# A change to a kernel

A Trainium2 kernel in raw Bass. Each change is traced through the code before it is run; then its result is given, and at the end why.

## The inputs

From the reference program:

~~~python
D_MODEL = 2048
BATCH = 1
SEQ = 512
DEPTH = 1
NSA_HEADS = 16
NSA_GROUPS = 4
NSA_HPG = NSA_HEADS // NSA_GROUPS
NSA_DIM = 64
NSA_WIDTH = NSA_HEADS * NSA_DIM
KV_WIDTH = NSA_GROUPS * NSA_DIM
N_KV_STREAMS = 6
CMP_BLOCK = 32
CMP_STRIDE = 16
CMP_HIDDEN = 256
SEL_BLOCK = 64
SEL_TOPK = 16
WINDOW = 512
QUERY_BLOCK = 128
SGU_GROUPS = 8
SGU_GROUP_DIM = 128
SGU_WIDTH = SGU_GROUPS * SGU_GROUP_DIM
SGU_CHUNK = 128
N_BRANCHES = 2
MEM_TOKENS = 256
MEM_HEADS = 4
MEM_DIM = 128
MEM_WIDTH = MEM_HEADS * MEM_DIM
FFN_HIDDEN = (8 * D_MODEL + 3 * 256 - 1) // (3 * 256) * 256
NORM_EPS = 1e-6
MASK_VALUE = -1e30
FORCED_SCORE = 1e6
IN_SPLITS = (NSA_WIDTH, N_KV_STREAMS * KV_WIDTH, NSA_HEADS * 3, SGU_WIDTH, SGU_WIDTH, N_BRANCHES * D_MODEL)
IN_WIDTH = sum(IN_SPLITS)
kernel_name = "hybrid_nsa_sgu_gated_block"
~~~

The reference program's inputs, by name, type and shape:

~~~text
x: float32 [1, 512, 2048]
mem: float32 [1, 256, 2048]
norm_mix_g: float32 [1, 2048]
w_in: float32 [1, 2048, 8752]
cmp_pe_k: float32 [1, 32, 64]
cmp_k_w1: float32 [1, 2048, 256]
cmp_k_b1: float32 [1, 256]
cmp_k_w2: float32 [1, 256, 64]
cmp_pe_v: float32 [1, 32, 64]
cmp_v_w1: float32 [1, 2048, 256]
cmp_v_b1: float32 [1, 256]
cmp_v_w2: float32 [1, 256, 64]
sgu_ln_g: float32 [1, 1024]
sgu_ln_b: float32 [1, 1024]
sgu_ws: float32 [1, 8, 128, 128]
sgu_b: float32 [1, 8, 128]
w_proj_a: float32 [1, 1024, 2048]
w_proj_b: float32 [1, 1024, 2048]
w_mix_out: float32 [1, 2048, 2048]
norm_cross_g: float32 [1, 2048]
norm_mem_g: float32 [1, 2048]
w_mq: float32 [1, 2048, 512]
w_mkv: float32 [1, 2048, 1024]
w_mo: float32 [1, 512, 2048]
norm_ffn_g: float32 [1, 2048]
w_ffn_in: float32 [1, 2048, 11264]
w_ffn_out: float32 [1, 5632, 2048]
norm_final_g: float32 [2048]
~~~

## The kernel

This version passes the check below. Parts that the changes do not touch are left out, as marked.

~~~python
import concourse.bass as bass
from concourse import mybir
from contextlib import ExitStack
F32 = mybir.dt.float32
F32R = mybir.dt.float32r
BF16 = mybir.dt.bfloat16
ACT = mybir.ActivationFunctionType
ALU = mybir.AluOpType
AX = mybir.AxisListType
P = 128
T = 512
TC = T // P
D = 2048
DK = D // P
MEM = 256
MC = MEM // P
HEADS, GROUPS, HD = 16, 4, 64
# ... lines 18 to 21 left out
SG = 8
MH = 4
# ... lines 24 to 28 left out
KIB = 1024
# ... lines 30 to 35 left out
class Phase:
    def __init__(self, prev, panels, quarters=4, groups=1, dmas=1):
# ... lines 38 to 54 left out
    def group(self, i, u):
        return self.group0 + self.ng * (2 * i + u)
    def at(self, p):
        return p // 2, p % 2
# ... lines 59 to 72 left out
    at, left, spent = [], list(range(tiles)), 0
    for step, cost in enumerate(costs):
# ... lines 75 to 84 left out
    ph, prev = {}, None
# ... lines 86 to 95 left out
def build(nc, x, mem, norm_mix_g, w_in, cmp_pe_k, cmp_k_w1, cmp_k_b1, cmp_k_w2, cmp_pe_v, cmp_v_w1,
# ... lines 97 to 99 left out
    PH = plan()
    ds = bass.ds
    with ExitStack() as ctx:
        def sem(name):
            return ctx.enter_context(nc.semaphore(name))
        base = (nc.sbuf_base + 63) // 64 * 64
        A = base + 32 * KIB
        B = A + 64 * KIB
        B2 = B + 32 * KIB
        C = B + 64 * KIB
        K = C + 40 * KIB
        def at(name, shape, dt, offset):
            return nc.alloc_sbuf_tensor_at(name, shape, dt, offset=offset)
# ... lines 113 to 115 left out
        act_hi = at("act_hi", [P, DK, T], F32R, A)
        act_lo = at("act_lo", [P, DK, T], F32R, A + 32 * KIB)
        x_rows = at("x_rows", [P, TC, D], F32, B)
        junk = at("junk", [P, D], F32, B2)
        small_rows = at("small_rows", [116, P], F32, C)
        kv_src = at("kv_src", [P, 2, GROUPS, T], F32, B2)
        blocks = [at(f"blocks_{s}", [P, 16, GROUPS, NCMP], F32, B2 + (16 + 8 * s) * KIB) for s in range(2)]
        w1 = [at(f"w1_{s}", [P, 16, CMP_HID], F32, B + 16 * KIB * s) for s in range(2)]
        hid_t = [at(f"hid_t_{s}", [P, 2, GROUPS * NCMP], F32, C + (16 + s) * KIB) for s in range(2)]
        vt = at("vt", [P, 2, T], F32, B2)
        gate_t = at("gate_t", [48, T], F32, B2 + 4 * KIB)
        q_t = at("q_t", [P, 8, T], F32, C)
        v_kv = at("v_kv", [P, 2, TC, 256], F32, C + 16 * KIB)
        k_t = at("k_t", [HD, 2, GROUPS, T], F32, C + 24 * KIB)
        qs = at("qs", [HD, HPG, T], F32, B)
# ... lines 131 to 133 left out
        o_parts = at("o_parts", [P, 2, 2, 3, HD], F32, B + 24 * KIB)
# ... lines 135 to 137 left out
        ws_rows = at("ws_rows", [P, SG, P], F32, B)
# ... lines 139 to 147 left out
        ws_t = at("ws_t", [P, SG, P], F32, C + 32 * KIB)
        rows_bc = at("rows_bc", [P, 2, 3, P], F32, C + 36 * KIB)
        gate_in = at("gate_in", [P, 2, 2, T], F32, C)
# ... lines 151 to 153 left out
        mem_rows = at("mem_rows", [P, MC, D], F32, C + 20 * KIB)
        x_cols = at("x_cols", [P, 2, TC, P], F32, C + 36 * KIB)
        mem_cols = at("mem_cols", [P, 2, MC, P], F32, C + 8 * KIB)
        xt = at("xt", [P, DK, T], F32, B)
        sq = at("sq", [P, 2, T], F32, C)
        sumsq = at("sumsq", [P, T], F32, C + 4 * KIB)
        rms_bc = at("rms_bc", [P, T], F32, C + 6 * KIB)
# ... lines 161 to 176 left out
        gated = at("gated", [P, T], F32, C + 32 * KIB)
# ... lines 178 to 184 left out
        def const(name, shape, dt=F32):
            size = mybir.dt.size(dt)
            for n in shape[1:]:
                size *= n
            t = at(name, shape, dt, spot[0])
            spot[0] += (size + 31) // 32 * 32
            return t
        ident = const("ident", [P, P])
# ... lines 193 to 196 left out
        valid = const("valid", [P, 1])
        eps = const("eps", [P, 1])
        cols = const("cols", [P, 116])
        ss = const("ss", [P, TC])
        rstd = const("rstd", [P, TC])
        bn = const("bn", [P, TC, 2, 6])
        mv_stat = const("mv_stat", [P, TC, 2])
        ln_rstd = const("ln_rstd", [P, TC])
        ln_shift = const("ln_shift", [P, TC])
        gates = const("gates", [P, TC, 48])
        kc_t = const("kc_t", [HD, GROUPS * NCMP])
        vc = const("vc", [NCMP, GROUPS, HD])
        vcg = const("vcg", [NCMP, HD])
        w2 = const("w2", [P, 2, 2, HD])
        neg_max = const("neg_max", [P, 4])
        den = const("den", [P, 2, 6])
        coef = const("coef", [P, 2, 6])
        assert spot[0] <= nc.sbuf_usable_end, spot[0]
        G_MIX, G_CROSS, G_MEM, G_FFN, G_FINAL, PE_K, PE_V, B1_K, B1_V = 0, 16, 32, 48, 64, 80, 96, 112, 114
        bank = [ctx.enter_context(nc.psum_tensor(f"bank{b}", [P, T], F32)) for b in range(8)]
# ... lines 217 to 221 left out
        banks_read = sem("banks_read")
# ... lines 223 to 239 left out
        ws_masked = sem("ws_masked")
        ws_turned = sem("ws_turned")
        ws_ready = sem("ws_ready")
# ... lines 243 to 257 left out
        kv_turned = sem("kv_turned")
        kv_rows_done = sem("kv_rows_done")
# ... lines 260 to 271 left out
        gates_open = sem("gates_open")
# ... lines 273 to 286 left out
        gates_landed = [sem("gates_landed0"), sem("gates_landed1")]
# ... lines 288 to 291 left out
        mem_landed = sem("mem_landed")
# ... lines 293 to 304 left out
        norm_inv = sem("norm_inv")
        xg_done = sem("xg_done")
        xg_hi = sem("xg_hi")
        xg_lo = sem("xg_lo")
        mvt_turned = sem("mvt_turned")
        mv_ready = sem("mv_ready")
# ... lines 311 to 317 left out
        m_pv = sem("m_pv")
        mo_hi_done = sem("mo_hi_done")
# ... lines 320 to 326 stand in the diff
        y_done = sem("y_done")
        y_turned = sem("y_turned")
# ... lines 329 to 331 left out
        def wait(eng, s, value):
            if not isinstance(value, int) or value > 0:
                eng.wait_ge(s, value)
        def runs(eng, n, body, peel=False):
            if peel:
                body(0)
            if n - peel > 0:
                with eng.Fori(1 if peel else 0, n) as i:
                    body(i)
# ... lines 341 to 346 left out
        GATE_TILES = 8 * DK
        HEAD_START = 3 * 3 * T
# ... lines 349 to 356 stand in the diff
        wo_v = w_mix_out[0].rearrange("(k p) n -> p k n", p=P)
        mq_v = w_mq[0].rearrange("(k p) n -> p k n", p=P)
# ... lines 359 to 365 left out
        def _(sp):
            def panel(ph, i, u, parts):
                s = ph.slot(u)
                wait(sp, split_done, ph.quarter(i, u) - ph.nq)
                for k0, k1, src in parts:
                    sp.dma_start(raw[:, s, k0:k1, 0:src.shape[2]], src).then_inc(raw_landed[s], 16)
# ... lines 372 to 376 left out
            for c in range(0, TC, 2):
                sp.dma_start(x_rows[:, c], x_v[:, c]).then_inc(x_landed[c], 16)
            columns(PH["c"], w_in_v, C_KV, peel=True)
            sp.wait_ge(turned, DK)
            for s, w in enumerate((cmp_k_w1, cmp_v_w1)):
                sp.dma_start(w1[s][:], w[0].rearrange("(k p) n -> p k n", p=P)).then_inc(w1_landed, 16)
# ... lines 383 to 389 left out
            ph = PH["ab"]
            def ab(i):
# ... lines 392 to 405 stand in the diff
                for u in range(2):
                    n = i * 2 + u
                    panel(ph, i, u, [(0, 16, wo_v[:, :, ds(n * P, P)])])
                    wait(sp, quarters_done, ph.quarter(i, u) - ph.nq)
                    sp.dma_start(x_cols[:, u], x_v[:, :, ds(n * P, P)]).then_inc(xcol_landed[u], 16)
            runs(sp, ph.n // 2, wo, peel=True)
            columns(PH["mk"], mkv_v, 0)
# ... lines 413 to 415 left out
            def mo(i):
                for u in range(2):
                    panel(ph, i, u, [(4 * j, 4 * j + 4, mo_v[:, :, ds((i * 2 + u) * 512 + j * P, P)]) for j in range(4)])
# ... lines 419 to 428 left out
            for c in range(TC):
                sp.wait_ge(y_done, c + 1)
                sp.dma_start(out_v[:, c], y_rows[:, c]).then_inc(stored, 16)
            sp.wait_ge(stored, 16 * TC)
        @block.tensor
        def _(pe):
# ... lines 435 to 446 left out
            def group(ph, i, u, hi, lo, n=T, m=P, extra=None, ready=None):
                g = ph.group(i, u)
                b = (ph.group0 + u) % 2
                wait(pe, banks_read, g - 1)
                dst = bank[b][0:m, 0:n]
                for q in range(ph.nq):
                    if extra and q == ph.nq - 1:
                        extra(dst)
                    if ready:
                        pe.wait_ge(ready[0], ready[1] + 4 * q + 4)
                    quarter(ph, i, u, q, dst, hi, lo, q == 0, q == ph.nq - 1, 4 * q, m)
# ... lines 458 to 495 left out
            for g in range(GROUPS):
                for hh in range(2):
                    mm = pe.matmul(bank[3][0:NCMP, g * HD:(g + 1) * HD], hid_t[1][:, hh, g * NCMP:(g + 1) * NCMP],
                                   w2[:, 1, hh], start=hh == 0, stop=hh == 1)
            mm.then_inc(cmp_out, 1)
            ph = PH["v"]
            pe.wait_ge(cmp_ready, 2)
            def kv_values(i):
# ... lines 504 to 517 stand in the diff
                mm = pe.transpose(bank[2][:, c * 48:(c + 1) * 48], gate_t[:, c * P:(c + 1) * P], ident[0:48, 0:48])
            mm.then_inc(kv_turned, 1)
            pe.wait_ge(gates_done, 1)
            ph = PH["merge"]
            def attention(j):
                n0 = j * ITEMS
                def gate_tiles(tiles):
                    for k in tiles:
                        p, t = divmod(k, DK)
                        if t == 0:
                            pe.wait_ge(banks_read, j * 8 + ph.group0 + p - 1)
# ... lines 529 to 533 left out
                for step in range(STEPS):
                    tiles = TILES_AT[step]
# ... lines 536 to 572 left out
                    if 0 <= step - PV_LAG < ITEMS:
# ... lines 574 to 582 left out
                        else:
                            for kj in range(qi + 1):
                                mm = pe.matmul(o, prob_t[:, t % 3, kj], v_kv[:, b - 1, kj, ds(j * HD, HD)], start=kj == 0, stop=kj == qi)
                        mm.then_inc(pv_done, 1)
                    if step >= OT_LAG and (step - OT_LAG) % 6 == 0:
                        unit = (step - OT_LAG) // 6
                        qi = unit % TC
                        pe.wait_ge(o_summed, j * UNITS + unit + 1)
                        if unit >= 2:
# ... lines 592 to 601 stand in the diff
                wait(pe, v_rows_done, n - 1)
                for c in range(TC):
                    mm = pe.transpose(bank[2 + u][:, c * P:(c + 1) * P], sv_t[:, u, c * P:(c + 1) * P], ident[:])
                mm.then_inc(v_turned, 1)
            def sgu_v(i):
                for u in range(2):
# ... lines 608 to 614 stand in the diff
            def mix(n, u):
                pe.wait_ge(vn_done, n + 1)
                wait(pe, mix_copied, n - 1)
                if isinstance(n, int) and n < 2:
                    pe.wait_ge(v_rows_done, SG)
                for c in range(TC):
                    mm = pe.matmul(bank[2 + u][:, c * P:(c + 1) * P], vn[:, u, c], ws_t[:, ds(n, 1), :],
# ... lines 622 to 632 left out
            def ab(i):
                for u in range(2):
                    for a, (h, l) in enumerate(((oa_hi, oa_lo), (ob_hi, ob_lo))):
                        wait(pe, banks_read, ph.group(i, u) + a - 1)
                        dst = bank[(ph.group0 + a) % 2][:]
# ... lines 638 to 643 left out
            def wo(i):
                for u in range(2):
# ... lines 646 to 649 left out
                    group(ph, i, u, hi16, lo16, extra=residual,
                          ready=(merge_lo_done, 0) if isinstance(i, int) and u == 0 else None)
# ... lines 652 to 654 left out
                    for c in range(MC):
                        mm = pe.transpose(bank[2 + u][:, c * P:(c + 1) * P], mem_cols[:, u, c], ident[:])
                    mm.then_inc(mem_turned, 1)
            runs(pe, ph.n // 2, wo, peel=True)
# ... lines 659 to 672 stand in the diff
                    group(ph, i, u, hm_h, hm_l, n=MEM)
                    pe.wait_ge(banks_read, ph.group(i, u) + 1)
                    wait(pe, mv_ready, i * 2 + u - 1)
                    for c in range(MC):
# ... lines 677 to 684 stand in the diff
                    h, q = divmod(step, 4)
# ... lines 686 to 691 stand in the diff
                    h, qi = divmod(t, TC)
                    if qi == 0:
# ... lines 694 to 709 stand in the diff
                    for c in range(MC):
                        mm = pe.matmul(bank[6 + h % 2][:, qi * P:(qi + 1) * P], mv_rows[:, c, h * P:(h + 1) * P],
                                       m_prob_t[:, t % 3, c], start=c == 0, stop=c == MC - 1)
                    mm.then_inc(m_pv, 1)
            pe.wait_ge(mo_lo_done, MH)
            ph = PH["mo"]
            def mo(i):
                for u in range(2):
                    for j in range(4):
# ... lines 719 to 725 stand in the diff
                for t in range(TC):
                    mm = pe.transpose(bank[2 + u][:, t * P:(t + 1) * P], x_out[:, u, t * P:(t + 1) * P], ident[:])
                mm.then_inc(y_turned, 1)
            tiles = 0
            for c, nk in enumerate(FFN_CHUNKS):
                ph = PH[f"f{c}"]
# ... lines 732 to 737 stand in the diff
                last = c == len(FFN_CHUNKS) - 1
                def fo(i):
                    for u in range(2):
                        group(ph, i, u, lambda k: ff_hi[:, k], lambda k: ff_lo[:, k],
                              ready=(ff_lo_done, tiles - nk) if isinstance(i, int) and u == 0 else None)
                        if last and not (isinstance(i, int) and i == 0 and u == 0):
                            turn_out(i * 2 + u - 1, 1 - u)
                runs(pe, ph.n // 2, fo, peel=True)
# ... lines 746 to 751 left out
        def _(dve):
            def split(ph, i, u, width=P, quarters=None):
                s = ph.slot(u)
                for q in quarters or range(ph.nq):
                    if q == 0:
                        dve.wait_ge(raw_landed[s], ph.landed(i, u))
                    n = ph.quarter(i, u) + q
                    wait(dve, quarters_done, n - ph.nq + 1)
                    src = raw[:, s, 4 * q:4 * q + 4, 0:width]
                    dve.tensor_copy(w_hi[:, q, :, 0:width], src).then_inc(hi_done, 1)
                    dve.wait_ge(hi_done, n + 1)
                    dve.tensor_tensor(w_lo[:, q, :, 0:width], src, w_hi[:, q, :, 0:width].bitcast(F32), ALU.subtract).then_inc(split_done, 1)
            def split_all(ph, start=0, peel=False):
                def body(i):
                    for u in range(2):
                        split(ph, i, u)
                if start == 0:
                    runs(dve, ph.n // 2, body, peel)
                else:
                    with dve.Fori(start, ph.n // 2) as i:
                        body(i)
# ... lines 773 to 860 left out
            dve.scalar_tensor_tensor(out=ln_shift[:], in0=mv_stat[:, :, 0], scalar=-1.0, in1=ln_rstd[:],
                                     op0=ALU.mult, op1=ALU.mult).then_inc(ln_ready, 1)
# ... lines 863 to 868 left out
            def mem_low(n, u):
                dve.wait_ge(mem_hi, n + 1)
                dve.scalar_tensor_tensor(out=hm_lo[:, ds(n, 1), :], in0=bank[2 + u][:, 0:MEM],
                                         scalar=cols[:, ds(n + G_MEM, 1)], in1=hm_hi[:, ds(n, 1), :].bitcast(F32),
                                         op0=ALU.mult, op1=ALU.subtract).then_inc(mem_lo, 1)
# ... lines 874 to 878 left out
            runs(dve, ph.n // 2, wo, peel=True)
            def inverse(n, buf):
                dve.wait_ge(norm_root, n + 1)
                dve.reciprocal(buf[:], buf[:]).then_inc(norm_inv, 1)
                dve.wait_ge(norm_inv, n + 1)
            def normed(k, done, gain):
                wait(dve, xg_hi, done + k - 1)
                wait(dve, xg_lo, done + k - 1)
                dve.scalar_tensor_tensor(out=xg[:, k % 2], in0=xt[:, k], scalar=cols[:, gain + k:gain + k + 1],
# ... lines 888 to 907 stand in the diff
                    dve.wait_ge(m_qk, t + 1)
                    wait(dve, m_exp, t - 3)
                    dve.tensor_reduce(neg_max[:, t % 4:t % 4 + 1], bank[2 + t % 2][:, 0:MEM], AX.X, ALU.max, negate=True).then_inc(m_max, 1)
                    dve.wait_ge(m_exp, t + 1)
                    dve.reciprocal(coef[:, 0, t % 3:t % 3 + 1], den[:, 0, t % 3:t % 3 + 1]).then_inc(m_inv, 1)
# ... lines 913 to 924 stand in the diff
                    dve.tensor_tensor(mo_lo[:, h], bank[6 + h % 2][:], mo_hi[:, h].bitcast(F32), ALU.subtract).then_inc(mo_lo_done, 1)
# ... lines 926 to 938 stand in the diff
            dve.wait_ge(norm_root, 3)
            dve.reciprocal(rstd[:], ss[:]).then_inc(rstd_done, 1)
# ... lines 941 to 943 left out
            for c in range(TC):
                dve.scalar_tensor_tensor(out=y_rows[:, c], in0=y_rows[:, c], scalar=rstd[:, c:c + 1], in1=final_g_bc[:],
                                         op0=ALU.mult, op1=ALU.mult).then_inc(y_done, 1)
        @block.scalar
        def _(act):
# ... lines 949 to 960 left out
            for s, w in enumerate((cmp_k_w2, cmp_v_w2)):
                act.dma_start(w2[:, s], w[0].rearrange("(k p) n -> p k n", p=P)).then_inc(sgu_landed, 16)
# ... lines 963 to 982 left out
            def cmp_streams(i):
                for u in range(2):
                    src = result(ph, i, u)
# ... lines 986 to 988 left out
                    a.then_inc(banks_read, 1)
            runs(act, ph.n // 2, cmp_streams)
            ph = PH["q"]
            def queries(i):
                for u in range(2):
                    act.activation(q_t[:, ds(i * 2 + u, 1), :], result(ph, i, u)[:], ACT.Copy, scale=HD ** -0.5).then_inc(banks_read, 1)
            runs(act, ph.n // 2, queries)
            for s in range(2):
                for hh in range(2):
                    act.wait_ge(hid_done, 2 * s + hh + 1)
                    act.activation(hid_t[s][:, hh], bank[4 + 2 * s + hh][:, 0:GROUPS * NCMP], ACT.Gelu_apprx_tanh,
                                   bias=cols[:, B1_K + 2 * s + hh:B1_K + 2 * s + hh + 1]).then_inc(hid_act, 1)
            ph = PH["k"]
            def keys(i):
                for u in range(2):
                    src = result(ph, i, u)
                    for g in range(2):
                        a = act.activation(k_t[:, ds(i, 1), 2 * u + g, :], src[g * HD:(g + 1) * HD, :], ACT.Copy)
                    a.then_inc(banks_read, 1)
            runs(act, ph.n // 2, keys)
            act.wait_ge(cmp_out, 1)
            act.activation(kc_t[:], bank[2][0:HD, 0:GROUPS * NCMP], ACT.Copy).then_inc(cmp_ready, 1)
            act.wait_ge(cmp_out, 2)
            act.activation(vc[:].rearrange("n g d -> n (g d)"), bank[3][0:NCMP, 0:GROUPS * HD], ACT.Copy).then_inc(cmp_ready, 1)
            ph = PH["v"]
            def values(i):
                for u in range(2):
                    n = i * 2 + u
# ... lines 1017 to 1027 stand in the diff
            def attention(j):
                n0 = j * ITEMS
                for pr in range(2):
                    if pr == 1:
                        act.activation(vcg[:], vc[:, ds(j, 1), :].rearrange("n a d -> n (a d)"), ACT.Copy).then_inc(staged, 1)
                    for e in range(2):
                        act.activation(qs[:, 2 * pr + e], q_t[e * HD:(e + 1) * HD, ds(j * 2 + pr, 1), :], ACT.Copy).then_inc(staged, 1)
                for step in range(STEPS):
# ... lines 1036 to 1047 left out
                    if step >= OT_LAG and (step - OT_LAG) % 6 == 0:
                        unit = (step - OT_LAG) // 6
                        act.wait_ge(o_turned, j * UNITS + unit + 1)
                        act.activation(oa_hi[:, ds(j * 2 + unit // TC, 1), unit % TC * P:(unit % TC + 1) * P],
                                       bank[6 + unit % 2][:, 6 * HD:6 * HD + P], ACT.Copy).then_inc(oa_hi_done, 1)
                    for k in (QUARTERS_AT[step - 1] if step else []) + (QUARTERS_AT[step] if step == STEPS - 1 else []):
                        if k % 4 == 3:
# ... lines 1055 to 1057 left out
                            act.activation(gate_out[:, p % 2], bank[(ph.group0 + p) % 2][:], ACT.Copy).then_inc(banks_read, 1)
                            act.wait_ge(banks_read, j * 8 + ph.group0 + p + 1)
                            act.dma_start(merge_dram[ds((j * 8 + p) * P, P), :], gate_out[:, p % 2]).then_inc(gate_stored[p % 2], 16)
# ... lines 1061 to 1069 stand in the diff
                act.activation(v_rows[:, :, ds(n * P, P)], bank[2 + u][:].rearrange("p (c f) -> p c f", c=TC), ACT.Copy).then_inc(v_rows_done, 1)
            def sgu_v(i):
                for u in range(2):
                    n = i * 2 + u
                    src = result(ph, i, u)
                    wait(act, v_turned, n - 1)
# ... lines 1076 to 1082 stand in the diff
            act.wait_ge(ln_ready, 2)
            ph = PH["su"]
            def mix_out(n, u):
                act.wait_ge(mix_done, n + 1)
                wait(act, ob_done, n)
                act.activation(mixed[:].rearrange("p c t -> p (c t)"), bank[2 + u][:], ACT.Copy).then_inc(mix_copied, 1)
                act.wait_ge(ob_done, n + 1)
                act.activation(ob_hi[:, ds(n, 1), :], ob[:], ACT.Copy).then_inc(ob_hi_done, 1)
            def rows_in(n, u):
                for r, src in enumerate((sgu_ln_g[0], sgu_ln_b[0], sgu_b[0].rearrange("g t -> (g t)"))):
                    act.dma_start(rows_bc[:, u, r], src[ds(n * P, P)].partition_broadcast(P)).then_inc(rows_landed[u], 16)
            def sgu_u(i):
                for u in range(2):
                    n = i * 2 + u
                    wait(act, vn_done, n - 1)
                    for c in range(TC):
                        a = act.activation(vz[:, u, c], v_rows[:, c, ds(n * P, P)], ACT.Identity,
                                           scale=ln_rstd[:, c:c + 1], bias=ln_shift[:, c:c + 1])
                    a.then_inc(vz_done, 1)
                    src = result(ph, i, u)
                    wait(act, ob_done, n - 1)
                    act.activation(ut[:, u], src[:], ACT.Gelu_apprx_tanh).then_inc(banks_read, 1)
# ... lines 1105 to 1110 left out
            runs(act, ph.n // 2 - 1, sgu_u, peel=True)
# ... lines 1112 to 1114 left out
            def merge_hi(n, u):
                act.wait_ge(merge_done, n + 1)
                act.activation(act_hi[:, ds(n, 1), :], merged[:, u], ACT.Copy).then_inc(merge_hi_done, 1)
# ... lines 1118 to 1128 stand in the diff
                    act.activation(pb[:, u], src[:], ACT.Copy).then_inc(banks_read, 1)
            ab(0)
            ab(1)
            act.wait_ge(mem_landed, 16)
            for c in range(MC):
                wait(act, mem_sq, c)
                act.activation(mem_junk[:], mem_rows[:, c], ACT.Square, accum_out=ss[:, c:c + 1]).then_inc(mem_sq, 1)
            act.wait_ge(mem_sq, MC)
            act.activation(rstd[:, 0:MC], ss[:, 0:MC], ACT.Sqrt, scale=1.0 / D, bias=eps[:]).then_inc(mem_rms, 1)
# ... lines 1138 to 1142 left out
            def wo(i):
                for u in range(2):
# ... lines 1145 to 1149 left out
                    src = result(ph, i, u)
                    wait(act, summed, n - 1)
                    act.activation(sq[:, u], src[:], ACT.Square).then_inc(squared, 1)
                    act.activation(xt[:, ds(n, 1), :], src[:], ACT.Copy).then_inc(banks_read, 1)
                    act.wait_ge(mem_turned, n + 1)
                    act.activation(hm_hi[:, ds(n, 1), :], bank[2 + u][:, 0:MEM], ACT.Copy, scale=cols[:, ds(n + G_MEM, 1)]).then_inc(mem_hi, 1)
            runs(act, ph.n // 2, wo, peel=True)
            def root(n, buf):
                act.wait_ge(norm_sum, n + 1)
                act.activation(buf[:], bank[4][:], ACT.Sqrt, scale=1.0 / D, bias=eps[:]).then_inc(norm_root, 1)
# ... lines 1160 to 1172 stand in the diff
                if n < 4:
                    act.activation(mk_t[:, n], src[:, 0:MEM], ACT.Copy).then_inc(banks_read, 1)
                else:
                    wait(act, mvt_turned, n - 5)
# ... lines 1177 to 1182 stand in the diff
                    h = step // 4 - 1
                    act.activation(mq_t[:, h], result(ph, h // 2, h % 2)[:], ACT.Copy, scale=P ** -0.5).then_inc(banks_read, 1)
                t = step - M_LAG
                if 0 <= t < M_ITEMS:
                    act.wait_ge(m_max, t + 1)
# ... lines 1188 to 1194 stand in the diff
                    act.activation(mo_hi[:, h], bank[6 + h % 2][:], ACT.Copy).then_inc(mo_hi_done, 1)
            def add_out(ph, i, u, g, n, tile, total):
                src = result(ph, i, u, g, g + 1 if ph.ng > 1 else None)
                wait(act, added, n - 1)
                act.activation(add_in[:, g % 2 if ph.ng > 1 else u], src[:], ACT.Copy).then_inc(banks_read, 1)
            def square(n, tile, b, buf, sq0):
# ... lines 1201 to 1206 stand in the diff
                    for j in range(4):
                        n = (i * 2 + u) * 4 + j
# ... lines 1209 to 1219 stand in the diff
                ph = PH[f"f{c}"]
                act.wait_ge(added, n_add)
# ... lines 1222 to 1228 stand in the diff
                    act.activation(ff_hi[:, ds(i, 1), :], ff[:], ACT.Copy).then_inc(ff_hi_done, 1)
                runs(act, nk, fi, peel=c == 0)
                tiles += nk
                ph = PH[f"o{c}"]
                last = c == len(FFN_CHUNKS) - 1
                def y_out(n, u):
                    act.wait_ge(y_turned, n + 1)
                    act.activation(y_rows[:, :, ds(n * P, P)], bank[2 + u][:].rearrange("p (c f) -> p c f", c=TC), ACT.Copy).then_inc(y_copied, 1)
                def fo(i):
                    for u in range(2):
                        n = i * 2 + u
                        src = result(ph, i, u)
                        wait(act, added, n_add + n - 1)
                        act.activation(add_in[:, u], src[:], ACT.Copy).then_inc(banks_read, 1)
# ... lines 1243 to 1255 left out
            act.activation(ss[:], bank[4][:, 0:TC], ACT.Sqrt, scale=1.0 / D, bias=eps[:]).then_inc(norm_root, 1)
        @block.gpsimd
        def _(pool):
# ... lines 1259 to 1275 left out
            for s in range(2):
                for g in range(GROUPS):
                    src = kv_src[:, s, g].rearrange("p (n k a) -> p a k n", k=8, a=2)[:, 0]
# ... lines 1279 to 1331 left out
            def split_lo(k, done):
                pool.wait_ge(xg_hi, done + k + 1)
                pool.tensor_tensor(act_lo[:, k], xg[:, k % 2], act_hi[:, k].bitcast(F32), ALU.subtract).then_inc(xg_lo, 1)
# ... lines 1335 to 1342 left out
            clear(sumsq, 2)
            ph = PH["mo"]
            def mo(i):
                for u in range(2):
                    for j in range(4):
                        n = (i * 2 + u) * 4 + j
                        pool.wait_ge(banks_read, ph.group(i, u) + j + 1)
                        pool.tensor_tensor(xt[:, ds(n, 1), :], xt[:, ds(n, 1), :], add_in[:, j % 2], ALU.add).then_inc(added, 1)
                        if not (isinstance(i, int) and n == 0):
# ... lines 1352 to 1365 stand in the diff
                    pool.tensor_tensor(ff_lo[:, ds(i, 1), :], ff[:], ff_hi[:, ds(i, 1), :].bitcast(F32), ALU.subtract).then_inc(ff_lo_done, 1)
                runs(pool, nk, fi, peel=c == 0)
                tiles += nk
                ph = PH[f"o{c}"]
                last = c == len(FFN_CHUNKS) - 1
                def fo(i):
                    for u in range(2):
                        n = i * 2 + u
                        pool.wait_ge(banks_read, ph.group(i, u) + 1)
# ... lines 1375 to 1403 left out
~~~

## The check

Each version is built for the chip and then run in the instruction-level simulator with its race detector on. The run must end, and the outputs must be finite and agree with the reference within bounds. A version can fail by a data race, a semaphore race, a deadlock, NaN or inf, wrong values, a read of memory that it has not written, or a refusal by the build. The simulator fills memory that was never written with NaN and refuses most reads of bytes that still belong to an earlier tile. The race detector takes semaphore waits and drains, with what follows from them, as order. Queue order serves between TensorE's matmuls and transposes, except in the row-tile case below; on another engine it does not order a compute instruction's write after an earlier compute instruction's read, whatever the distance. It also counts as data races, when nothing orders them, two engines on one PSUM bank and 32-partition quadrant, reads included; two matmuls from different row tiles of one tiling mode into one bank and quadrant; and two Pool instructions in which different Q7 cores both read or both write the same 16 partitions, the cores being counted from each operand's start partition. A wait on an engine's compute instruction covers its earlier compute instructions. Most reads of SBUF or PSUM bytes last written under another tensor's name are refused, padding included.

## Change 1, to the kernel above

~~~diff
--- before.py
+++ after.py
@@ -320,7 +320,8 @@
         mo_lo_done = sem("mo_lo_done")
         copied = sem("copied")
         added = sem("added")
-        gated_done = sem("gated_done")
+        gate_scaled = sem("gate_scaled")
+        gate_silu = sem("gate_silu")
         ff_done = sem("ff_done")
         ff_hi_done = sem("ff_hi_done")
         ff_lo_done = sem("ff_lo_done")
@@ -349,8 +350,10 @@
         TILES_AT = spread(GATE_TILES, [step_cost(items, step, T_LAG, PV_LAG) - (0 if step else HEAD_START) for step in range(STEPS)])
         QUARTERS_AT = [[k // 4 for k in tiles if k % 4 == 3] for tiles in TILES_AT]
         AHEAD = 3
-        M_ITEMS, M_LAG = MH * TC, 5
-        M_STEPS = M_ITEMS + M_LAG + 3
+        M_ITEMS, M_LAG = MH * TC, 4
+        M_T_LAG, M_PV_LAG = M_LAG + 2, M_LAG + 3
+        M_STEPS = M_ITEMS + M_PV_LAG + 1
+        NORMED_AT = (0, 0, 3, 2, 2, 2, 2, 2)
         w_in_v = w_in[0].rearrange("(k p) n -> p k n", p=P)
         wa_v = w_proj_a[0].rearrange("(k p) n -> p k n", p=P)
         wb_v = w_proj_b[0].rearrange("(k p) n -> p k n", p=P)
@@ -392,14 +395,15 @@
                 for u in range(2):
                     n = i * 2 + u
                     panel(ph, i, u, [(0, 8, wa_v[:, :, ds(n * P, P)]), (8, 16, wb_v[:, :, ds(n * P, P)])])
-                    if isinstance(i, int) and i == 0 and u == 0:
+                    if isinstance(i, int) and u == 0:
                         sp.wait_ge(ob_lo_done, SG)
                         for b in range(2):
                             sp.wait_ge(gate_stored[b], 16 * DK)
-                        sp.dma_start(mem_rows[:], mem[0].rearrange("(c p) n -> p c n", p=P)).then_inc(mem_landed, 16)
                     wait(sp, merge_done, n - 1)
                     for b in range(2):
                         sp.dma_start(gate_in[:, u, b], merge_dram[ds(n * P + b * DK * P, P), :]).then_inc(gates_landed[u], 16)
+                if isinstance(i, int):
+                    sp.dma_start(mem_rows[:], mem[0].rearrange("(c p) n -> p c n", p=P)).then_inc(mem_landed, 16)
             runs(sp, ph.n // 2, ab, peel=True)
             ph = PH["wo"]
             def wo(i):
@@ -504,14 +508,18 @@
                 for u in range(2):
                     n = i * 2 + u
                     group(ph, i, u, hi16, lo16)
-                    pe.wait_ge(banks_read, ph.group(i, u) + 1)
-                    wait(pe, kv_rows_done, n - 1)
-                    for c in range(TC):
-                        mm = pe.transpose(bank[2 + u][:, c * P:(c + 1) * P], vt[:, u, c * P:(c + 1) * P], ident[:])
-                    mm.then_inc(kv_turned, 1)
+                    if not (isinstance(i, int) and n == 0):
+                        turn_values(n - 1, 1 - u)
+            def turn_values(n, u):
+                pe.wait_ge(banks_read, PH["v"].group0 + n + 1)
+                wait(pe, kv_rows_done, n - 1)
+                for c in range(TC):
+                    mm = pe.transpose(bank[2 + u][:, c * P:(c + 1) * P], vt[:, u, c * P:(c + 1) * P], ident[:])
+                mm.then_inc(kv_turned, 1)
             runs(pe, ph.n // 2, kv_values, peel=True)
             ph = PH["g"]
             group(ph, 0, 0, hi16, lo16, m=48)
+            turn_values(3, 1)
             pe.wait_ge(banks_read, ph.groups_end())
             pe.wait_ge(kv_rows_done, 4)
             for c in range(TC):
@@ -592,10 +600,6 @@
                             pe.wait_ge(oa_lo_done, j * UNITS + unit - 1)
                         pe.transpose(bank[6 + unit % 2][:, 6 * HD:6 * HD + P], o_rows[:, unit % 2], ident[:]).then_inc(o_turned, 1)
             runs(pe, GROUPS, attention)
-            pe.wait_ge(ws_masked, 1)
-            for g in range(SG):
-                mm = pe.transpose(bank[4 + g // 4][:, (g % 4) * P:(g % 4 + 1) * P], ws_rows[:, g], ident[:])
-            mm.then_inc(ws_turned, 1)
             ph = PH["sv"]
             def turn_v(n, u):
                 pe.wait_ge(banks_read, ph.group0 + n + 1)
@@ -608,7 +612,13 @@
                     group(ph, i, u, hi16, lo16)
                     if not (isinstance(i, int) and i == 0 and u == 0):
                         turn_v(i * 2 + u - 1, 1 - u)
-            runs(pe, ph.n // 2, sgu_v, peel=True)
+            sgu_v(0)
+            pe.wait_ge(ws_masked, 1)
+            for g in range(SG):
+                mm = pe.transpose(bank[4 + g // 4][:, (g % 4) * P:(g % 4 + 1) * P], ws_rows[:, g], ident[:])
+            mm.then_inc(ws_turned, 1)
+            with pe.Fori(1, ph.n // 2) as i:
+                sgu_v(i)
             turn_v(ph.n - 1, 1)
             ph = PH["su"]
             pe.wait_ge(ws_ready, 2)
@@ -659,14 +669,16 @@
             def norm_total(src, tiles):
                 pe.wait_ge(summed, tiles)
                 pe.matmul(bank[4][:], ones[:], src[:], start=True, stop=True).then_inc(norm_sum, 1)
-            norm_total(sumsq, DK)
             pe.wait_ge(mem_lo, DK)
             hm_h, hm_l = (lambda k: hm_hi[:, k]), (lambda k: hm_lo[:, k])
             ph = PH["mk"]
             def mem_keys(i):
                 for u in range(2):
                     group(ph, i, u, hm_h, hm_l, n=MEM)
-            runs(pe, ph.n // 2, mem_keys)
+            group(ph, 0, 0, hm_h, hm_l, n=MEM)
+            norm_total(sumsq, DK)
+            group(ph, 0, 1, hm_h, hm_l, n=MEM)
+            mem_keys(1)
             ph = PH["mv"]
             def mem_values(i):
                 for u in range(2):
@@ -677,8 +689,6 @@
                         mm = pe.transpose(bank[2 + u][:, c * P:(c + 1) * P], mv_t[:, u, c * P:(c + 1) * P], ident[:])
                     mm.then_inc(mvt_turned, 1)
             runs(pe, ph.n // 2, mem_values, peel=True)
-            pe.wait_ge(xg_lo, DK)
-            pe.wait_ge(mv_ready, 4)
             ph = PH["mq"]
             for step in range(M_STEPS):
                 if step < 16:
@@ -686,6 +696,8 @@
                     i, u = ph.at(h)
                     if q == 0:
                         pe.wait_ge(banks_read, ph.group0 + h - 1)
+                    if h == 0:
+                        pe.wait_ge(xg_lo, 4 * q + 4)
                     quarter(ph, i, u, q, bank[(ph.group0 + h) % 2][:], hi16, lo16, q == 0, q == 3, 4 * q)
                 t = step - M_LAG
                 if 0 <= t < M_ITEMS:
@@ -694,16 +706,18 @@
                         pe.wait_ge(banks_read, ph.group0 + h + 1)
                     wait(pe, m_exp, t - 1)
                     pe.matmul(bank[2 + t % 2][:, 0:MEM], mq_t[:, h, qi * P:(qi + 1) * P], mk_t[:, h], start=True, stop=True).then_inc(m_qk, 1)
-                t = step - M_LAG - 1
+                t = step - M_T_LAG
                 if 0 <= t < M_ITEMS:
                     pe.wait_ge(m_norm, t + 1)
                     wait(pe, m_ptc, t - 1)
                     for c in range(MC):
                         mm = pe.transpose(bank[4 + t % 2][:, c * P:(c + 1) * P], m_prob_n[:, t % 3, c * P:(c + 1) * P], ident[:])
                     mm.then_inc(m_pt, 1)
-                t = step - M_LAG - 2
+                t = step - M_PV_LAG
                 if 0 <= t < M_ITEMS:
                     h, qi = divmod(t, TC)
+                    if t == 0:
+                        pe.wait_ge(mv_ready, 4)
                     pe.wait_ge(m_ptc, t + 1)
                     if qi == 0:
                         wait(pe, mo_lo_done, h - 1)
@@ -719,7 +733,6 @@
                         wait(pe, banks_read, ph.group(i, u) + j - 1)
                         quarter(ph, i, u, j, bank[(ph.group0 + j) % 2][:], lambda k: mo_hi[:, k], lambda k: mo_lo[:, k], True, True, 0)
             runs(pe, ph.n // 2, mo)
-            norm_total(sumsq, 2 * DK)
             def turn_out(n, u):
                 pe.wait_ge(added, n + 3 * DK + 1)
                 wait(pe, y_copied, n - 1)
@@ -732,6 +745,8 @@
                 def fi(i):
                     for u in range(2):
                         group(ph, i, u, hi16, lo16, ready=(xg_lo, DK) if c == 0 and u == 0 and isinstance(i, int) else None)
+                        if c == 0 and u == 0 and isinstance(i, int):
+                            norm_total(sumsq, 2 * DK)
                 runs(pe, ph.n // 2, fi, peel=c == 0)
                 tiles += nk
                 ph = PH[f"o{c}"]
@@ -888,20 +903,23 @@
                                          in1=rms_bc[:], op0=ALU.mult, op1=ALU.mult).then_inc(xg_done, 1)
             split(PH["mk"], 0, 0)
             mem_low(DK - 1, 1)
+            split(PH["mk"], 0, 1)
             inverse(0, rms_bc)
             k = 0
-            for n in range(1, 8):
-                for _ in range(3 if n < 3 else 2):
+            for n in range(2, 8):
+                for _ in range(NORMED_AT[n]):
                     normed(k, 0, G_CROSS)
                     k += 1
                 split(PH["mk" if n < 4 else "mv"], n % 4 // 2, n % 2)
-            assert k == DK
             quarters = [(PH["mq"], p, q) for p in range(4) for q in range(4)] + [(PH["mo"], 0, q) for q in range(4)]
             def split_next():
                 m, p, q = quarters.pop(0)
                 split(m, *m.at(p), quarters=(q,))
             for _ in range(AHEAD):
                 split_next()
+            while k < DK:
+                normed(k, 0, G_CROSS)
+                k += 1
             for step in range(M_STEPS):
                 t = step - M_LAG
                 if 0 <= t < M_ITEMS:
@@ -913,12 +931,12 @@
                     dve.wait_ge(m_inv, t + 1)
                     wait(dve, m_pt, t - 2)
                     dve.tensor_scalar(m_prob_n[:, t % 3], m_prob[:, t % 3], coef[:, 0, t % 3:t % 3 + 1], None, ALU.mult).then_inc(m_norm, 1)
-                t = step - M_LAG - 1
+                t = step - M_T_LAG
                 if 0 <= t < M_ITEMS:
                     dve.wait_ge(m_pt, t + 1)
                     wait(dve, m_pv, t - 2)
                     dve.tensor_copy(m_prob_t[:, t % 3].rearrange("p c q -> p (c q)"), bank[4 + t % 2][:, 0:MEM]).then_inc(m_ptc, 1)
-                t = step - M_LAG - 3
+                t = step - M_PV_LAG - 1
                 if t >= 0 and t % TC == TC - 1:
                     h = t // TC
                     dve.wait_ge(mo_hi_done, h + 1)
@@ -926,13 +944,26 @@
                 if quarters and step < 16 + 4 - AHEAD:
                     split_next()
             assert not quarters
+            def gained_low(n):
+                dve.wait_ge(xg_hi, DK + n + 1)
+                dve.scalar_tensor_tensor(out=act_lo[:, ds(n, 1), :], in0=xt[:, ds(n, 1), :], scalar=cols[:, ds(n + G_FFN, 1)],
+                                         in1=act_hi[:, ds(n, 1), :].bitcast(F32), op0=ALU.mult, op1=ALU.subtract).then_inc(xg_lo, 1)
             split(PH["mo"], 0, 1)
-            split_all(PH["mo"], start=1)
-            split(PH["f0"], 0, 0)
+            def mo(i):
+                for u in range(2):
+                    for q in range(4):
+                        split(PH["mo"], i, u, quarters=(q,))
+                        gained_low((i * 2 + u - 2) * 4 + q)
+            with dve.Fori(1, PH["mo"].n // 2) as i:
+                mo(i)
+            for u in range(2):
+                for q in range(4):
+                    if u == 1:
+                        gained_low(DK - 4 + q)
+                    split(PH["f0"], 0, u, quarters=(q,))
+                    if u == 0:
+                        gained_low(DK - 8 + q)
             inverse(1, rms_bc)
-            for k in range(DK):
-                normed(k, DK, G_FFN)
-            split(PH["f0"], 0, 1)
             split_all(PH["f0"], start=1)
             for name in ("o0", "f1", "o1", "f2", "o2"):
                 split_all(PH[name])
@@ -1017,11 +1048,18 @@
                     src = result(ph, i, u)
                     wait(act, kv_turned, n - 1)
                     act.activation(vt[:, u], src[:], ACT.Copy).then_inc(banks_read, 1)
-                    act.wait_ge(kv_turned, n + 1)
-                    act.activation(v_kv[:, ds(i, 1), :, u * P:(u + 1) * P], bank[2 + u][:].rearrange("p (c f) -> p c f", c=TC), ACT.Copy).then_inc(kv_rows_done, 1)
+                    if u == 1:
+                        value_rows(n - 1, i, 0)
+                    elif not (isinstance(i, int) and n == 0):
+                        value_rows(n - 1, i - 1, 1)
+            def value_rows(n, i, u):
+                act.wait_ge(kv_turned, n + 1)
+                dst = v_kv[:, i] if isinstance(i, int) else v_kv[:, ds(i, 1)].rearrange("p a c f -> p (a c) f")
+                act.activation(dst[:, :, u * P:(u + 1) * P], bank[2 + u][:].rearrange("p (c f) -> p c f", c=TC), ACT.Copy).then_inc(kv_rows_done, 1)
             runs(act, ph.n // 2, values, peel=True)
             ph = PH["g"]
             act.activation(gate_t[:], result(ph, 0, 0)[0:48, :], ACT.Copy).then_inc(banks_read, 1)
+            value_rows(3, 1, 1)
             act.wait_ge(kv_turned, 5)
             act.activation(gates[:].rearrange("p c g -> p (c g)"), bank[2][:, 0:TC * 48], ACT.Sigmoid).then_inc(gates_done, 1)
             ph = PH["merge"]
@@ -1061,9 +1099,6 @@
             runs(act, GROUPS, attention, peel=True)
             act.wait_ge(oa_lo_done, GROUPS * UNITS)
             act.dma_start(ws_rows[:], sgu_ws[0].rearrange("g t s -> t g s")).then_inc(ws_landed, 16)
-            act.wait_ge(ws_turned, 1)
-            for h in range(2):
-                act.activation(ws_t[:, 4 * h:4 * h + 4].rearrange("p g t -> p (g t)"), bank[4 + h][:], ACT.Copy).then_inc(ws_ready, 1)
             ph = PH["sv"]
             def v_out(n, u):
                 act.wait_ge(v_turned, n + 1)
@@ -1076,7 +1111,12 @@
                     act.activation(sv_t[:, u], src[:], ACT.Gelu_apprx_tanh).then_inc(banks_read, 1)
                     if not (isinstance(i, int) and n == 0):
                         v_out(n - 1, 1 - u)
-            runs(act, ph.n // 2, sgu_v, peel=True)
+            sgu_v(0)
+            act.wait_ge(ws_turned, 1)
+            for h in range(2):
+                act.activation(ws_t[:, 4 * h:4 * h + 4].rearrange("p g t -> p (g t)"), bank[4 + h][:], ACT.Copy).then_inc(ws_ready, 1)
+            with act.Fori(1, ph.n // 2) as i:
+                sgu_v(i)
             v_out(ph.n - 1, 1)
             act.wait_ge(ln_stats, 3 * TC)
             act.activation(ln_shift[:], mv_stat[:, :, 1], ACT.Sqrt, bias=eps[:]).then_inc(ln_sqrt, 1)
@@ -1118,11 +1158,11 @@
             def ab(i):
                 for u in range(2):
                     n = i * 2 + u
-                    act.wait_ge(gates_landed[u], i * 32 + 32)
-                    act.activation(gate_in[:, u], gate_in[:, u], ACT.Sigmoid).then_inc(gates_open, 1)
                     src = result(ph, i, u, 0, 2)
                     wait(act, merge_done, n - 1)
                     act.activation(pa[:, u], src[:], ACT.Copy).then_inc(banks_read, 1)
+                    act.wait_ge(gates_landed[u], i * 32 + 32)
+                    act.activation(gate_in[:, u], gate_in[:, u], ACT.Sigmoid).then_inc(gates_open, 1)
                     if not (isinstance(i, int) and n == 0):
                         merge_hi(n - 1, 1 - u)
                     src = result(ph, i, u, 1, 4)
@@ -1160,13 +1200,13 @@
             def split_hi(k, done):
                 act.wait_ge(xg_done, done + k + 1)
                 act.activation(act_hi[:, k], xg[:, k % 2], ACT.Copy).then_inc(xg_hi, 1)
-            root(0, rms_bc)
             k = 0
             for n in range(8):
-                if n > 0:
-                    for _ in range(3 if n < 3 else 2):
-                        split_hi(k, 0)
-                        k += 1
+                if n == 1:
+                    root(0, rms_bc)
+                for _ in range(NORMED_AT[n]):
+                    split_hi(k, 0)
+                    k += 1
                 ph = PH["mk" if n < 4 else "mv"]
                 i, u = n % 4 // 2, n % 2
                 src = result(ph, i, u)
@@ -1177,6 +1217,9 @@
                     act.activation(mv_t[:, u], src[:, 0:MEM], ACT.Copy).then_inc(banks_read, 1)
                     act.wait_ge(mvt_turned, n - 3)
                     act.activation(mv_rows[:, :, (n - 4) * P:(n - 3) * P], bank[2 + u][:, 0:MEM].rearrange("p (c f) -> p c f", c=MC), ACT.Copy).then_inc(mv_ready, 1)
+            while k < DK:
+                split_hi(k, 0)
+                k += 1
             ph = PH["mq"]
             for step in range(M_STEPS + 1):
                 if step in (4, 8, 12, 16):
@@ -1188,7 +1231,7 @@
                     wait(act, m_norm, t - 2)
                     act.activation(m_prob[:, t % 3], bank[2 + t % 2][:, 0:MEM], ACT.Exp, bias=neg_max[:, t % 4:t % 4 + 1],
                                    accum_out=den[:, 0, t % 3:t % 3 + 1]).then_inc(m_exp, 1)
-                t = step - M_LAG - 3
+                t = step - M_PV_LAG - 1
                 if t >= 0 and t % TC == TC - 1:
                     h = t // TC
                     act.wait_ge(m_pv, TC * (h + 1))
@@ -1201,6 +1244,8 @@
                 act.wait_ge(added, n + 1)
                 wait(act, summed, sq0 - 1)
                 act.activation(buf, xt[:, ds(tile, 1), :], ACT.Square).then_inc(squared, 1)
+            def gained_high(n):
+                act.activation(act_hi[:, ds(n, 1), :], xt[:, ds(n, 1), :], ACT.Copy, scale=cols[:, ds(n + G_FFN, 1)]).then_inc(xg_hi, 1)
             ph = PH["mo"]
             def mo(i):
                 for u in range(2):
@@ -1209,11 +1254,11 @@
                         add_out(ph, i, u, j, n, n, DK)
                         if not (isinstance(i, int) and n == 0):
                             square(n - 1, n - 1, 1 - j % 2, sq[:, 1 - j % 2], DK + n - 1)
+                            gained_high(n - 1)
             runs(act, ph.n // 2, mo, peel=True)
             square(DK - 1, DK - 1, 1, sq[:, 1], 2 * DK - 1)
+            gained_high(DK - 1)
             root(1, rms_bc)
-            for k in range(DK):
-                split_hi(k, DK)
             tiles = 0
             n_add = DK
             for c, nk in enumerate(FFN_CHUNKS):
@@ -1222,7 +1267,9 @@
                 def fi(i):
                     src = result(ph, i, 0)
                     wait(act, ff_done, tiles + i)
-                    act.activation(gated[:], src[:], ACT.Silu).then_inc(banks_read, 1)
+                    act.activation(gated[:], src[:], ACT.Copy).then_inc(banks_read, 1)
+                    act.wait_ge(gate_scaled, 2 * (tiles + i) + 1)
+                    act.activation(gated[:], gated[:], ACT.Silu).then_inc(gate_silu, 1)
                     src = result(ph, i, 1)
                     act.activation(up[:], src[:], ACT.Copy).then_inc(banks_read, 1)
                     act.wait_ge(ff_done, tiles + i + 1)
@@ -1352,14 +1399,18 @@
                             total(sumsq, sq[:, 1 - j % 2], n - 1 + DK)
             runs(pool, ph.n // 2, mo, peel=True)
             total(sumsq, sq[:, 1], 2 * DK - 1)
-            for k in range(DK):
-                split_lo(k, DK)
             clear(sumsq_f, 3)
+            pool.wait_ge(norm_inv, 2)
             tiles = 0
             for c, nk in enumerate(FFN_CHUNKS):
                 ph = PH[f"f{c}"]
                 def fi(i):
+                    pool.wait_ge(banks_read, ph.group(i, 0) + 1)
+                    pool.tensor_tensor(gated[:], gated[:], rms_bc[:], ALU.mult).then_inc(gate_scaled, 1)
+                    pool.wait_ge(gate_silu, tiles + i + 1)
+                    pool.tensor_tensor(gated[:], gated[:], rms_bc[:], ALU.mult).then_inc(gate_scaled, 1)
                     pool.wait_ge(banks_read, ph.group(i, 1) + 1)
+                    pool.wait_ge(gate_scaled, 2 * (tiles + i) + 2)
                     wait(pool, ff_lo_done, i + tiles)
                     pool.tensor_tensor(ff[:], gated[:], up[:], ALU.mult).then_inc(ff_done, 1)
                     pool.wait_ge(ff_hi_done, i + tiles + 1)
~~~

### Trace

1. Hunks, in diff order.
   - Semaphores: `gated_done` becomes `gate_scaled` and `gate_silu`.
   - Lags: `M_LAG` 4, `M_T_LAG` 6, `M_PV_LAG` 7; `NORMED_AT` is added.
   - SP: the `mem_rows` load moves after both `gate_in` loads of trip 0.
   - PE/ACT "v": the transpose of `vt` into banks 2/3 and the `v_kv` copy run one panel late.
   - PE/ACT "sv": the `ws_rows` transposes (banks 4/5) and `ws_t` copies move after `sgu_v(0)`.
   - PE "mk": `norm_total` (bank 4) goes between the first two groups; ACT and DVE reorder root, inverse, normed and split.
   - PE "mq": the `xg_lo` wait is per quarter, the `mv_ready` wait goes to the first PV, and new lags apply.
   - "mo": `act_hi`/`act_lo` hold gain times `xt`, without the rms factor.
   - FFN: Pool multiplies `gated` by `rms_bc` twice per tile.
   - ACT "ab": the sigmoid moves after the `pa` copy.

2. `mem_rows`: 2·2048·4 = 16 KiB at C+20..36; `gate_in` is C..C+8. The load runs once (integer `i` only), after `ob_lo_done` and both `gate_stored` waits on the same queue. ACT waits for `mem_landed` 16 after `ab(0)` and `ab(1)`. The moved sigmoid still precedes its `gates_open` increment, and `pa` needs only `result` and `merge_done`. Both close.

3. Can the "v" lag deadlock? PE issues group n, then turn n-1, which needs `banks_read` group0+n. ACT copies `vt` n, which needs group n and `kv_turned` n-1, then runs `value_rows(n-1)`, which needs `kv_turned` n.
   - n=0: PE group 0, no turn; ACT copies `vt[0]`.
   - n=1: PE group 1 and turn 0 into bank 2; ACT then copies rows 0 with `(0, 0, 0)`.
   - n=2, `i`=1: ACT passes `i-1`, u=1, so row 0, second half.
   - Tail: `turn_values(3, 1)` follows group "g", and `value_rows(3, 1, 1)` follows `gate_t`.
   
   `vt[u]` is rewritten at n after `kv_turned` n-1, which covers the read of n-2. `gate_t` at B2+4 KiB lies beyond `vt`. Gate transposes wait for `kv_rows_done` 4. No cycle, no overlap.

4. "sv": ACT in `sgu_v(0)` needs turn 0, which PE issues inside `sgu_v(0)` before it waits for `ws_masked`. The `ws_rows` DMA is already issued. Banks 4/5 differ from the 0/1 and 2/3 in use, and `mix` comes after `ws_ready` 2. Closes on printed lines.

5. "mk": PE runs group 0, `norm_total`, group 1. DVE runs split 0, `mem_low(15)`, split 1, `inverse(0)`. ACT reads result 0, then root, then result 1. `inverse` needs `norm_root`, which needs only `summed` DK and group 0. NORMED_AT sums to 3+2·5 = 13 on both engines, and the `while k < DK` loops add 13..15. The three early mq splits wait on their landed panel and on mv quarters, which do not need xg 13..15. No cycle.

6. mq: does dropping the early `mv_ready` wait let m_qk overwrite bank 2 under an ACT read? At t=0 PE waits for `banks_read` group0+1. That ACT copy comes after ACT's mv reads, and a wait on a compute instruction covers earlier compute instructions of the engine. Closes.
   - Step 4: quarter 4 was split at DVE step 1; qk item 0 follows the read of head 0.
   - Step 8: item 4 waits for head 1, whose quarters ran in steps 4 to 7.
   - At PE step s, T item s-6 needs `m_norm` from DVE step s-2; PV item s-7 needs `m_ptc` from DVE step s-1.
   - `m_prob_n[t%3]` waits for `m_pt` t-2, covering item t-3.
   - Last: PV 15 at step 22, `mo_lo` at step 23, and M_STEPS = 16+7+1 = 24.
   
   Splits: 3 ahead plus 17 steps = 20. All counts agree.

7. mo: `gained_high(n)` follows `square`, so after `added` n+1; `gained_low(n)` waits for `xg_hi` DK+n+1. In DVE trip `i`, `gained_low((i*2+u-2)*4+q)` concerns a panel two back, so its need is met. In the tail, `split(f0,0,1,q)` waits for quarter q of group 0, which needs `xg_lo` DK+4q+4; `gained_low(12+q)` has by then brought it to DK+13+q. `inverse(1)` needs `norm_total`, issued after group 0. No deadlock. Operands follow `mem_low` in form: ScalarE scale by a column, VectorE subtraction in SBUF.

8. FFN arithmetic: `gated` = g, then g·r, Silu, then silu(g·r)·r, times the unscaled up. That equals silu(g·r)·(up·r). Pool touches SBUF only. ACT rewrites `gated` after `ff_done` and waits for `gate_scaled` 2(tiles+i)+1. Correct in value if `rms_bc` survives.

9. Does `rms_bc` survive? It is `[P, T]` F32 at C+6..8 KiB, and formerly died before the FFN. Now `pool.tensor_tensor(gated[:], gated[:], rms_bc[:], ALU.mult)` reads it for every tile of every chunk.
   - FFN_HIDDEN is 17151 // 768 · 256 = 5632, so 44 tiles. Chunk names f0 to f2 give three chunks, the largest at least 15 tiles.
   - `ff_hi` and `ff_lo` hold a chunk in 4-byte words (`ff_hi` is bitcast to F32): 15·2 KiB = 30 KiB each.
   - A (64 KiB) is filled by `act_hi` and `act_lo`, live through all chunks. `xt` fills B..B2 and is live.
   - The 32 KiB below A match `raw` (2·16·128·4 = 16 KiB) plus `w_hi` and `w_lo` (8 KiB each). K holds constants.

10. What remains is B2..C+40 = 72 KiB, with `gated` printed at C+32..34. Two 30 KiB blocks must lie within B2..C+32, which is 64 KiB, since only 6 KiB follows `gated`. With `rms_bc` at B2+38..40, the room before it is 38 KiB (one block) and the room after it is 24 KiB (none). So one of the blocks covers `rms_bc`. The placement lines are left out, but on this arithmetic no placement avoids it. The separate `sumsq_f` points the same way.

11. Which failure does this give? The overlapped tile is written after `ff_done` i+1, hence after Pool's reads of `rms_bc` for tile i. Once that tile is written, the next trip multiplies by `rms_bc` whose bytes were last written as `ff_hi` or `ff_lo`. The check refuses such a read. Were it Pool's own `ff_lo`, an unordered pair might be flagged too, but the foreign read happens on every schedule.

12. Forecast: the reorderings close on their waits, and the lengthened life of `rms_bc` does not. The first failure expected is a refused read of `rms_bc` bytes that belong to an FFN tile. Doubt remains because the placements are inferred from space.

Verdict before the run: it reads memory that it has not written, or goes out of bounds (chance of passing: 21 in 100).

### Result

The version read memory that it had not written, or went out of bounds.

~~~text
RuntimeError: Attempt to read data for sbuf tensor rms_bc_99 (id: 56) accessed memory that's potentially conflicting with
  - ff_lo_115 (line 112, 
~~~

## Trying a fix

Steps 9 to 11 found it: the refused `rms_bc_99` is the factor Pool now reads in every chunk, and `ff_lo_115` the overlapping tile, before the message is cut. `rms_bc` needs 2 KiB free until then; dead `vc`, `vcg` and `w2` give 1024 + 256 + 1024 = 2304 bytes.

~~~diff
--- before.py
+++ after.py
@@ -158,5 +158,4 @@
         sq = at("sq", [P, 2, T], F32, C)
         sumsq = at("sumsq", [P, T], F32, C + 4 * KIB)
-        rms_bc = at("rms_bc", [P, T], F32, C + 6 * KIB)
         xg = at("xg", [P, 2, T], F32, C + 8 * KIB)
         hm_hi = at("hm_hi", [P, DK, MEM], F32R, B2)
@@ -206,4 +205,5 @@
         gates = const("gates", [P, TC, 48])
         kc_t = const("kc_t", [HD, GROUPS * NCMP])
+        rms_bc = at("rms_bc", [P, T], F32, spot[0])
         vc = const("vc", [NCMP, GROUPS, HD])
         vcg = const("vcg", [NCMP, HD])
~~~

`rms_bc` takes 2048 of the 2304 bytes from the start of `vc`, outside the FFN tiles, and `spot[0]` does not grow. `root(0, rms_bc)` writes it after `norm_sum`, so after the attention and `w2` matmuls. The risks are a left-out late reader of `vc`, `vcg` or `w2`, and a race elsewhere in this wide change that the early stop hid; the printed waits show neither. Chance of passing: 82 in 100.

The patched version passed the check.

The run confirms that `rms_bc` survives the FFN at its new place and that the reordered hunks pass together; no hunk was tested alone, and the patched version was not run on a chip. The patch cures the fault: it moves the bytes, adds no wait and gives up no part of the change. "dead" for `vc`, `vcg` and `w2` was in part a guess at left-out lines, which the passing check bears out.

## Why change 1 failed

The deciding rule stands in the check: most reads of SBUF or PSUM bytes last written under another tensor's name are refused. Before the change, the last readers of `rms_bc` were the `normed` calls. The first FFN group waited for `xg_lo`, which followed them, so no FFN tile could be written before the last read.

A chip would be harmed too: by the code, later tiles would be scaled by `ff_lo` values instead of the reciprocal root (not run).

The trace in hindsight. Steps 9 and 10 decided it. The offsets of `ff_hi` and `ff_lo` are left out, so the overlap was inferred; the message settles it for `ff_lo`. The 72 KiB, 38 KiB and 24 KiB recount correctly, and 5632 / 128 gives 44 tiles. Step 10's "only 6 KiB follows `gated`" holds from C+34 to C+40. Step 9's layout of the first 32 KiB was a guess that nothing printed confirms. Step 4's "Closes on printed lines" claims too much: the instruction that increments `ws_masked` is left out. The patched version keeps the changed order of steps 3 to 7, which it passed with.

To carry over. When a change makes later code read a buffer placed at a fixed offset, list every tensor placed over those bytes and check that none is written between the write that this code reads and the new last read.
